# A change to a kernel

A Trainium2 kernel in Tile. Each change is traced through the code before it is run; then its result is given, and at the end why.

## The inputs

From the reference program:

~~~python
D_MODEL = 1024
BATCH = 1
SEQ = 512
DEPTH = 2
HEAD_DIM = 64
N_HEADS = D_MODEL // HEAD_DIM
BRANCH_WIDTH = N_HEADS * HEAD_DIM
N_MIXERS = 2
DILATED_PAIRS = ((128, 1), (512, 4), (2048, 16))
N_DIL_GROUPS = len(DILATED_PAIRS)
T5_BUCKETS = 32
T5_MAX_DISTANCE = 1024
GRID_W = 64
NA_ROWS = 8
NA_COLS = 16
NA_COL_BLOCK = 16
NA_SLAB = NA_COL_BLOCK + NA_COLS
RMS_EPS = 1e-6
NEG_INF = -1e30
N_A_LAYERS = (DEPTH + N_MIXERS - 1) // N_MIXERS
N_B_LAYERS = DEPTH // N_MIXERS
A_IN_COLS = N_DIL_GROUPS * 3 * BRANCH_WIDTH + BRANCH_WIDTH
B_IN_COLS = 4 * BRANCH_WIDTH
kernel_name = "hybrid_dilated_neighbourhood_encoder"
_drawn_inputs = setup_inputs
def setup_inputs(seed: int = 0) -> dict:
    key = jax.random.key(seed)
    ks = jax.random.split(key, 13)
    f32 = jnp.float32
    x = jax.random.normal(ks[0], (BATCH, SEQ, D_MODEL), f32)
    norm_gain = 1.0 + 0.02 * jax.random.normal(ks[1], (DEPTH, D_MODEL), f32)
    a_w_in = jax.random.normal(ks[2], (N_A_LAYERS, D_MODEL, A_IN_COLS), f32) * D_MODEL ** -0.5
    a_w_out = jax.random.normal(ks[3], (N_A_LAYERS, BRANCH_WIDTH, D_MODEL), f32) * BRANCH_WIDTH ** -0.5
    a_q_gain = 1.0 + 0.02 * jax.random.normal(ks[4], (N_A_LAYERS, N_DIL_GROUPS, HEAD_DIM), f32)
    a_k_gain = 1.0 + 0.02 * jax.random.normal(ks[5], (N_A_LAYERS, N_DIL_GROUPS, HEAD_DIM), f32)
    t5_bias = 0.1 * jax.random.normal(ks[6], (N_DIL_GROUPS * N_HEADS, T5_BUCKETS), f32)
    b_w_in = jax.random.normal(ks[7], (N_B_LAYERS, D_MODEL, B_IN_COLS), f32) * D_MODEL ** -0.5
    b_w_out = jax.random.normal(ks[8], (N_B_LAYERS, BRANCH_WIDTH, D_MODEL), f32) * BRANCH_WIDTH ** -0.5
    b_q_gain = 1.0 + 0.02 * jax.random.normal(ks[9], (N_B_LAYERS, HEAD_DIM), f32)
    b_k_gain = 1.0 + 0.02 * jax.random.normal(ks[10], (N_B_LAYERS, HEAD_DIM), f32)
    b_rpb = 0.1 * jax.random.normal(ks[11], (N_B_LAYERS, N_HEADS, 2 * NA_ROWS - 1, 2 * NA_COLS - 1), f32)
    return {"x": x, "norm_gain": norm_gain, "a_w_in": a_w_in, "a_w_out": a_w_out,
            "a_q_gain": a_q_gain, "a_k_gain": a_k_gain, "t5_bias": t5_bias,
            "b_w_in": b_w_in, "b_w_out": b_w_out, "b_q_gain": b_q_gain,
            "b_k_gain": b_k_gain, "b_rpb": b_rpb}
def setup_inputs(seed=0):
    import zlib
    import numpy as np
    out = dict(_drawn_inputs(seed))
    spreads = {}
    factors = {'norm_gain': 8.0,
     'a_q_gain': 8.0,
     'a_k_gain': 8.0,
     't5_bias': 8.0,
     'b_q_gain': 8.0,
     'b_k_gain': 8.0,
     'b_rpb': 7.248}
    for name, (base, spread) in spreads.items():
        noise = np.random.default_rng([zlib.crc32(name.encode()), seed]).standard_normal(out[name].shape)
        drawn = base * np.exp(spread * noise) if base else spread * noise
        out[name] = __import__('jax').numpy.asarray(drawn.astype(out[name].dtype))
    for name, factor in factors.items():
        out[name] = (out[name] * factor).astype(out[name].dtype)
    return out
~~~

## The kernel

This version passes the check below. Parts that the changes do not touch are left out, as marked.

~~~python
import math
from contextlib import ExitStack
from functools import partial
from itertools import chain, cycle, islice
import numpy as np
import concourse.bass as bass
import concourse.tile as tile
from concourse import mybir
from concourse.masks import make_identity
from concourse._compat import with_exitstack
F32 = mybir.dt.float32
F32R = mybir.dt.float32r
# ... lines 13 to 16 left out
PSUM = bass.MemoryType.PSUM
DRAM = bass.MemoryType.DRAM
P = 128
S = 512
D = 1024
DH = 64
NHC = 8
KT = 8
EPS = 1e-6
SCALE = DH ** -0.5
BIG = 1e30
EXT = S + 64
# ... lines 29 to 31 left out
PB = 4
# ... lines 33 to 52 left out
):
# ... lines 54 to 58 left out
    wk = ctx.enter_context(tc.tile_pool(name="wk", bufs=2))
    ps_acc = ctx.enter_context(tc.tile_pool(name="ps_acc", bufs=4, space=PSUM))
    ps_side = ctx.enter_context(tc.tile_pool(name="ps_side", bufs=4, space=PSUM))
    dr = ctx.enter_context(tc.tile_pool(name="dr", bufs=1, space=DRAM))
    def sb(t, off, dims):
        return bass.AP(t.tensor, t.offset + off, [t.ap[0]] + dims)
    mid_rc = lambda t: sb(t, 64, [[128, 3], [1, 8], [8, 16]])
    edge_rc = lambda t: sb(t, 0, [[448, 2], [1, 8], [8, 8]])
    mid_q = lambda t: sb(t, 0, [[128, 3], [16, 8], [1, 16]])
    edge_q = lambda t: sb(t, 384, [[64, 2], [8, 8], [1, 8]])
    mid_o = lambda t: sb(t, 64, [[128, 3], [16, 8], [1, 16]])
    edge_o = lambda t: sb(t, 0, [[448, 2], [8, 8], [1, 8]])
# ... lines 71 to 74 left out
    def bank(name):
        return ps_side.tile([P, 512], F32, tag="side", name=name)
# ... lines 77 to 80 left out
    one = cp.tile([P, 1], F32, name="one")
# ... lines 82 to 87 left out
    y_d = dr.tile([P, NHC, S], F32, name="y_d")
# ... lines 89 to 99 left out
        for _ in range(3):
# ... lines 101 to 108 left out
    turn, pool = [0], [[2, 5]]
# ... lines 110 to 118 left out
    class Raw:
        def __init__(self, off, cols):
            self.off, self.cols, self.first, self.last, self.tile = off, cols, None, None, None
        def used(self, at):
            self.first = at if self.first is None else min(self.first, at)
            self.last = at if self.last is None else max(self.last, at)
    class Plan:
        def __init__(self):
            self.jobs, self.raws, self.sums = [], [], {}
        def raw(self, off, cols=1024):
            self.raws.append(Raw(off, cols))
            return self.raws[-1]
        def use(self, raw, n):
            step = 384 if n == 384 else 512
            for c in range(0, raw.cols, step):
                raw.used(len(self.jobs))
                self.jobs.append((raw, c, step, min(n, step)))
        def plain(self, off, n, ks):
            per = 1024 // n
            for k in range(0, ks, per):
                m = min(per, ks - k)
                self.use(self.raw(off + k * n, m * n), n)
        def sum(self, at, dst, a, b, eng):
            for raw in (dst, a, b):
                raw.used(at)
            self.sums.setdefault(at, []).append(lambda: eng.tensor_add(home(dst), a.tile, b.tile))
        def add(self, at, dst, off):
            dst.used(at)
            src = lambda: w[:, off : off + dst.cols]
            self.sums.setdefault(at, []).append(
                lambda: nc.gpsimd.dma_start(dst.tile, src(), accum_op=ALU.add)
            )
        def mixed(self, hc):
            b, j = hc * A_HC, len(self.jobs)
            b11, b21, b12, b22 = ([self.raw(b + 2048 * n + 1024 * i) for i in range(2)] for n in range(4))
# ... lines 154 to 167 stand in the diff
                due = max(0, raw.first - (0 if raw.off is None else ahead(raw)))
                if len(free) == SLOTS:
                    due = max(due, free.pop(0) + 1)
                assert due <= raw.first, (due, raw.first)
                free.append(raw.last)
                free.sort()
                at.setdefault(due, []).append(raw)
            return at
# ... lines 176 to 179 left out
    for hc in range(1, NHC):
        plan.mixed(hc)
    plan.plain((NHC - 1) * A_HC + 1024 * KT, 128, KT)
    plan.plain((NHC - 1) * A_HC + 1152 * KT, 128, KT)
    mixed_jobs = len(plan.jobs)
    def outs(b):
# ... lines 186 to 188 left out
    outs(A_OUT)
    for hc in range(NHC):
        plan.plain(B_IN + hc * B_HC, 384, KT)
        plan.plain(B_IN + hc * B_HC + 384 * KT, 128, KT)
    outs(B_OUT)
    def lead(raw):
        return 4 if raw.first < start_jobs else 12 if raw.first < mixed_jobs else 6
# ... lines 196 to 200 left out
    def load(raw):
# ... lines 202 to 204 left out
        dst, src = raw.tile[:, : raw.cols], w[:, raw.off : raw.off + raw.cols]
        if not begun:
            nc.sync.dma_start(dst[:, :512], src[:, :512])
            begun.append(load_x(1, 2))
            dst, src = dst[:, 512:], src[:, 512:]
# ... lines 210 to 214 left out
        for at, (raw, c, step, n) in enumerate(plan.jobs):
# ... lines 216 to 228 left out
    clock = [0.0]
    stamp = {("qk", -1): 0, ("w", -1): 0}
    stamp |= {("yb", -i, "y"): 0 for i in (1, 2, 3)}
    def matmul(o, l, r, share=1, **kw):
        cols = max(r.free_size() / 2.4, l.free_size() / 1.2)
        clock[0] += (cols if r.dtype == F32R else r.free_size() * 4 / 2.4 * l.free_size() / P) / share
        nc.tensor.matmul(o, l, r, **kw)
    def transpose(o, i):
        clock[0] += 109
        nc.tensor.transpose(o, i, ident)
# ... lines 239 to 242 left out
    def mm3_heads(os, lh, ll, rh, rl, last):
        for n, (l, r) in enumerate(((lh, rh), (lh, rl), (ll, rh))):
            for hd in range(2):
                hs = slice(64 * hd, 64 * hd + 64)
                matmul(os[hd], l(hs), r(hs), share=2, start=(n == 0), stop=(last and n == 2))
    timers = []
    def later_on(delay, job):
        timers.append((clock[0] + delay, job))
        timers.sort(key=lambda t: t[0])
# ... lines 252 to 258 left out
    def product(acc, stat, open_, evac, guard=None):
        if open_:
            acc += [ps_acc.tile([P, 512], F32, tag="acc", name="acc") for _ in range(2)]
# ... lines 262 to 273 left out
        acc = {i: ps_acc.tile([P, 512], F32, tag="acc", name="acc") for i in range(4)}
# ... lines 275 to 289 left out
    def project_t(acc):
        acc.append(ps_acc.tile([P, 512], F32, tag="acc", name="acc"))
# ... lines 292 to 295 left out
    def squares(v, ss, i, ns, on_act=True):
# ... lines 297 to 301 left out
        nc.vector.tensor_reduce(
            ss[:, i * ns : (i + 1) * ns], sq.rearrange("p (a b) -> p a b", b=64), axis=AX.X, op=ALU.add
        )
    later = []
    def head_norm(raw, ss, ns, held):
        rs = wk.tile([P, 32], F32, tag="rs", name="rs")
        rsqrt(nc.vector, rs[:, : 4 * ns], ss[:, : 4 * ns], 4 * ns, 1.0 / DH)
        def scale():
            for i in range(4):
# ... lines 311 to 313 left out
                if held:
                    tc.keep_in_program_order(m)
        if held:
            later.append(scale)
        else:
            scale()
    def transpose4(raw, c):
        tp = bank("tp")
# ... lines 322 to 335 stand in the diff
        pa = bank("pa")
        for t in range(4):
            matmul(pa[:, P * t : P * t + P], rs_n[:, t : t + 1].to_broadcast([P, P]), ident, start=True, stop=True)
# ... lines 339 to 341 left out
    pq = wk.tile([P, 4096], F32, tag="pt", name="pt", bufs=1)
    x_all = pq.rearrange("p (k t) -> p k t", k=KT)
    def load_x(k0, k1):
        nc.sync.dma_start(x_all[:, k0:k1, :], xt[:, k0:k1, :])
# ... lines 346 to 355 left out
    busy = bank("busy")
    for _ in range(9):
# ... lines 358 to 363 left out
    for i, (a, b) in enumerate(((0, 3), (1, 4), (2, 5), (6, 7))):
# ... lines 365 to 387 left out
    def mix():
        x11, x12, x21, x22 = (x_all[:, k : k + KH, t : t + H] for t in (0, H) for k in (0, KH))
        t = wk.tile([P, 2, KH, H], F32, tag="tr", name="mixed", bufs=1)
        a, b = t[:, 0], t[:, 1]
        def put(n, src, eng):
            nc.scalar.copy(mix_h[:, n], src)
            eng.tensor_sub(mix_l[:, n], src, mix_h[:, n].bitcast(F32))
# ... lines 395 to 410 left out
        oh = wk.tile([32, 896], F32, tag="k12", name="oh", bufs=1)
# ... lines 412 to 432 left out
    st = {}
    rk = wk.tile([P, 4096], F32, tag="rawk", name="rawk", bufs=1)
    def part(n, cols=512):
# ... lines 436 to 444 left out
        return wk.tile([P, 4, 512], F32, tag="rawq", name="rawq", bufs=1)
    def sums():
        return wk.tile([P, 32], F32, tag="ss", name="ss")
    def project_qk(n, ns, key, hc, guard, first=False, **kw):
        box = []
        def evac(i, acc):
            if not box:
                box.append(raw_q() if key == "rawq" else part(0) if key == "rawk" else raw_b(hc, n))
                box.append(sums())
            raw, ss = box
            dst, src = raw[:, i, :], acc[:, :n]
            if first:
                nc.scalar.copy(dst, src)
                return
            nc.scalar.activation(dst, src, AF.Copy, scale=rs_n[:, i : i + 1])
            squares(raw[:, i, : ns * 64], ss, i, ns, key != "raw")
        tile_of = lambda hn: lambda k, i: hn[:, k, P * i : P * (i + 1)]
        yield from project(tile_of(hn_h), tile_of(hn_l), n, evac, guard, **kw)
        raw, ss = box
        if first:
            st["first"] = raw, ss
            stamp["first",] = clock[0]
            return
        normed(raw, ss, ns, key, hc)
    def normed(raw, ss, ns, key, hc):
        head_norm(raw, ss, ns, key == "raw")
        st[key, hc] = raw
        stamp[key, hc] = clock[0]
    def first_out():
        raw, ss = st.pop("first")
# ... lines 475 to 478 left out
        normed(raw, ss, 8, "rawq", 0)
    def gate_a(hc):
        acc = []
# ... lines 482 to 488 stand in the diff
        acc = []
# ... lines 490 to 497 stand in the diff
        if hc == 0:
            yield from project_qk(512, 8, "rawq", hc, None, first=True, need="na")
            yield from project_qk(512, 4, "rawk", hc, ("rs", "a"), after=renorm)
            yield ("mix",)
            return
        kv, a, b, c, box = part(hc), [], [], [], [sums(), sums()]
        hn = lambda k0, t0: lambda k: (t[:, k0 + k, t0 : t0 + H] for t in (hn_h, hn_l))
        mixed = lambda n: lambda k: (t[:, n, k, :] for t in (mix_h, mix_l))
        def keep(i, acc):
            nc.scalar.copy(kv[:, 2 + i, :], acc)
        def put11(i, acc):
            nc.scalar.copy(kv[:, i, :], acc)
# ... lines 510 to 525 left out
            t = kv[:, 2 + i, :]
            nc.vector.tensor_add(t, t, acc)
            squares(t[:, :256], box[0], 2 + i, 4)
# ... lines 529 to 534 stand in the diff
        yield from product(b, mixed(1), True, put_u)
# ... lines 536 to 552 stand in the diff
            tp = transpose4(raw, g * P)
            nc.scalar.activation(k12[:, g, :], tp, AF.Copy, scale=gk[:, g + 1 : g + 2])
# ... lines 555 to 573 stand in the diff
            yield
        stamp["q", hc] = 0
        st["q", hc] = q0h, q0l, q12, k0h, k0l
    def v_a(hc):
        yield "wait", ("vt", hc), 2500
        vt = st.pop(("vt", hc))
        tp = bank("tp")
        for i in range(4):
            transpose(tp[:, i * P : (i + 1) * P], vt[:, i * P : (i + 1) * P])
        st["v0"] = wk.tile([P, 2, 4, P], F32, tag="k12", name="v0", bufs=1)[:, 0]
        nc.scalar.copy(st["v0"], tp.rearrange("p (i c) -> p i c", i=4))
        yield
    def put_k(parts, g):
        for dh, _, src in parts:
            nc.scalar.activation(dh, src, AF.Copy, scale=gk[:, g : g + 1])
        for dh, dl, src in parts:
            nc.vector.scalar_tensor_tensor(
                dl, src, gk[:, g : g + 1], dh.bitcast(F32), op0=ALU.mult, op1=ALU.subtract
            )
    def side_by_side(o, mms, first=True):
        for i, (d, v, r) in enumerate(mms):
            for hd in range(2):
                hs = slice(64 * hd, 64 * hd + 64)
                matmul(d(o[hs]), v(hs), r(hd), start=(first and i == 0), stop=(i == len(mms) - 1))
    def gated(hc, gt, eg):
        st["gate", hc] = gt, silu(gt, eg)
        chores.append(st["gate", hc][1])
        stamp["gate", hc] = clock[0]
    def silu(gt, eg):
        for c in range(0, S, S // 2):
            g, e = gt[:, c : c + S // 2], eg[:, c : c + S // 2]
            i = nc.vector.scalar_tensor_tensor(g, e, 1.0, g, op0=ALU.add, op1=ALU.mult)
            tc.keep_in_program_order(i)
            yield
    def normalise(pr, mn):
        nc.vector.reciprocal(mn[:, 3:4], mn[:, 2:3])
        nc.scalar.activation(pr, pr, AF.Copy, scale=mn[:, 3:4])
    def put_y(hc, o, permuted, last):
        gt, rest = st.pop(("gate", hc))
        for _ in rest:
            pass
        if last and permuted:
            for c in range(4):
                q = slice(P * c, P * c + P)
                of = lambda t: t.rearrange("p (s x) -> p s x", x=16)[:, :, 4 * c : 4 * c + 4]
                nc.vector.tensor_mul(of(gt), of(gt), of(o))
                src = gt.rearrange("p (t ja x) -> p x ja t", t=4, ja=8)[:, 4 * c : 4 * c + 4]
                h, l = (t[:, hc, q].rearrange("p (x ja t) -> p x ja t", x=4, ja=8) for t in (st["y_h"], st["y_l"]))
# ... lines 622 to 650 stand in the diff
        stamp["ya", hc, "y"] = 0
    def bias_a(hc):
        e0 = wk.tile([P, 2, 256], F32, tag="e0", name="e0", bufs=1)
        e12 = wk.tile([P, 4, 224], F32, tag="e12", name="e12", bufs=1)
        for hd in range(2):
            h = 2 * hc + hd
            nc.sync.dma_start(
                e0[:, hd, :],
                bass.AP(l0_d.tensor, l0_d.offset + h * 1600 + 127, [[400, 4], [-4, 32], [1, 256]]),
            )
            for g in range(2):
                nc.sync.dma_start(
                    e12[:, 2 * hd + g, :],
                    bass.AP(l12_d.tensor, l12_d.offset + h * 512 + 256 * g + 31, [[0, 4], [-1, 32], [1, 224]]),
                )
        return e0, e12
    def bias_b(hc):
        e = wk.tile([P, 2, 384], F32, tag="k12" if hc % 2 else "e12", name="eb", bufs=1)
        for hd in range(2):
# ... lines 670 to 674 left out
            for i, st in enumerate((120, 56)):
# ... lines 676 to 680 left out
    class turner:
        def __init__(self, run):
            self.run, self.left = run, 4
            self.t = wk.tile([P, 2048], F32, tag="tr", name="tr", bufs=1)
        def put(self, src, n, off):
            dst = sb(self.t, off, [[32, n // P], [self.run, 4], [1, 32]])
            nc.vector.transpose(dst, src[:, :n].rearrange("p (i b k) -> p i b k", b=4, k=32))
        def send(self, dst, wait, pace, key=None):
            run = self.run
            d = dr.tile([4, P, run], F32, tag="td", name="td", bufs=2)
            place = dst.rearrange("p (a x) -> p a x", a=4)
            def write(b):
                tc.keep_in_program_order(nc.sync.dma_start(d[b], self.t[:, b * run : b * run + run]))
            def read(b):
                src = d[b].rearrange("(a k) x -> k a x", a=4)
                tc.keep_in_program_order(nc.sync.dma_start(place[32 * b : 32 * b + 32], src))
                self.left -= 1
                if key and not self.left:
                    stamp[key] = clock[0]
# ... lines 700 to 724 stand in the diff
                cs, n = (64, 192) if t == 0 else (0, 192) if t == 3 else (0, 256)
                tiles.append((t, [bank("log") for _ in range(2)], cs, n))
            for t, lgs, cs, n in tiles:
                ks = slice(P * t + cs, P * t + cs + n)
                qs = slice(P * t, P * t + P)
                mm3_heads(
                    [lg[:, cs : cs + n] for lg in lgs],
                    lambda hs: q0h[hs, qs], lambda hs: q0l[hs, qs],
                    lambda hs: k0h[hs, ks], lambda hs: k0l[hs, ks], False,
                )
# ... lines 735 to 747 stand in the diff
                            )
            return [
                (hd, t, *minima(hd, t, lgs[hd], cs, n)) for t, lgs, cs, n in tiles for hd in range(2)
            ]
        def minima(hd, t, lg, cs, n):
# ... lines 753 to 761 stand in the diff
                in1=e0[:, hd, cs : cs + n],
                scale=1.0,
                scalar=3.0e38,
                op0=ALU.add,
                op1=ALU.min,
                accum_out=mn[:, 0:1],
            )
            v = lambda t_: t_[:, 256:512].rearrange("p (g c) -> p g c", g=2)
            nc.vector.tensor_tensor_reduce(
                out=v(pr),
# ... lines 772 to 774 left out
                scalar=mn[:, 0:1],
                op0=ALU.add,
                op1=ALU.min,
                accum_out=mn[:, 1:2],
            )
            return pr, pr[:, cs:512], mn
# ... lines 781 to 847 stand in the diff
                    exponents(row, mn)
                    normalise(row, mn)
                yield 4000
                for hd, t, pr, _, _ in held:
                    turn_p(hd, t, pr)
                    yield
            yield from v_a(hc)
            yield "wait", ("gate", hc), 500
# ... lines 856 to 861 stand in the diff
        def pump(until=None):
            while True:
                tick()
                if until is not None and until in stamp:
                    return
                if wait[0] is not None:
                    key, delay = wait[0]
                    if key not in stamp:
                        assert until is None, (key, until)
                        return
                    due[0] = max(due[0], stamp[key] + delay)
                    wait[0] = None
                if until is None and clock[0] < due[0]:
                    return
                v = next(side, "end")
                if v == "end":
                    assert until is None or until in stamp, until
                    return
                if isinstance(v, tuple):
                    wait[0] = v[1:]
                else:
                    due[0] = clock[0] + (next(gap[0]) if v is None else v)
# ... lines 884 to 888 left out
    def out_product(key, sink):
        acc = {}
        def step(k, tiles):
            h, l = next(wsteps)
            for i, f in enumerate(tiles):
                c = slice(P * i, P * i + P)
                mm3(acc[f], h[:, c], l[:, c], st["y_h"][:, k, :], st["y_l"][:, k, :], k == 0, k == KT - 1)
                if k == KT - 1:
                    sink(f, acc[f])
                yield
        for f in range(4):
            acc[f] = ps_acc.tile([P, 512], F32, tag="acc", name="acc")
# ... lines 901 to 912 left out
        acc[7] = ps_acc.tile([P, 512], F32, tag="acc", name="acc")
# ... lines 914 to 939 left out
    def main_b(hc):
        yield from project_qk(384, 4, "raw", hc, ("qk", hc - 1) if hc else ("rs", "b"))
        acc = []
# ... lines 943 to 945 left out
        gt = wk.tile([P, S], F32, name="gt", **third)
# ... lines 947 to 953 left out
    def side_b(hc):
        if hc >= 2 and far(hc - 2):
            yield "wait", ("raw", hc), 1500
# ... lines 957 to 961 left out
        yield "wait", ("raw", hc), 12000 if hc < NHC - 1 else 11000
        raw = st.pop(("raw", hc))
        e = st.pop(("e", hc))
        qh = wk.tile([P, 512], F32R, tag="q0h", name="qh", bufs=1)
        ql = wk.tile([P, 512], F32R, tag="q0l", name="ql", bufs=1)
        kh = wk.tile([P, EXT], F32R, tag="k0h", name="kh", bufs=1)[:, :S]
        kl = wk.tile([P, EXT], F32R, tag="k0l", name="kl", bufs=1)[:, :S]
        tp = transpose4(raw, 0)
        for src, dst in ((mid_rc(tp), mid_q(qh)), (edge_rc(tp), edge_q(qh))):
            nc.scalar.copy(dst, src)
        for src, h, l in (
            (mid_rc(tp), mid_q(qh), mid_q(ql)),
            (edge_rc(tp), edge_q(qh), edge_q(ql)),
        ):
            nc.vector.tensor_sub(l, src, h.bitcast(F32))
        yield 2500 if hc < NHC - 1 else 2000
        tp = transpose4(raw, P)
# ... lines 979 to 981 left out
        pt, turners = pq[:, 2048 * (hc % 2) : 2048 * (hc % 2) + 2048], []
        at = lambda a, hd, i: 448 * a + 224 * hd + 32 * i
        def scores(u):
            lgs = [bank("log") for _ in range(2)]
            for b in (2 * u, 2 * u + 1):
                if b < 3:
                    m = lambda t_, hs: t_[hs, P * b : P * b + 256]
                else:
                    m = lambda t_, hs: sb(t_[hs], 0, [[384, 2], [1, P]])
                qs = slice(P * b, P * b + P)
                o = 256 * (b % 2)
                mm3_heads(
                    [lg[:, o : o + 256] for lg in lgs],
                    lambda hs: qh[hs, qs], lambda hs: ql[hs, qs], lambda hs: m(kh, hs), lambda hs: m(kl, hs), True,
                )
            return [(hd, u, softmax(hd, u, lgs[hd])) for hd in range(2)]
        def softmax(hd, u, lg):
            pr = wk.tile([P, 512], F32, tag="p", name="p", bufs=PB)
            for b in (2 * u, 2 * u + 1):
                mn = wk.tile([P, 4], F32, tag="mn", name="mn", bufs=4)
# ... lines 1002 to 1008 left out
                for rows, c in parts:
                    nc.vector.tensor_tensor_reduce(
# ... lines 1011 to 1015 left out
                        op0=ALU.add,
                        op1=ALU.min,
                        accum_out=mn[rows, 0:1],
                    )
                nc.scalar.activation(
                    pr[:, o : o + n], pr[:, o : o + n], AF.Exp, bias=mn[:, 0:1], scale=-1.0, accum_out=mn[:, 2:3]
                )
                normalise(pr[:, o : o + n], mn)
            return pr
        def turn_p(hd, u, pr):
            tp = bank("tp")
            n = 4 if u == 0 else 3
            for i in range(n):
                transpose(tp[:, i * P : (i + 1) * P], pr[:, i * P : (i + 1) * P])
            dst = sb(pt, at(0, hd, 4 * u), [[32, n], [448, 4], [1, 32]])
            nc.vector.tensor_copy(dst, tp[:, : n * P].rearrange("p (i a r) -> p i a r", i=n, a=4))
        def weigh():
            assert not any(t.left for t in turners)
            o = bank("o")
            mms = []
            for d, n, m, i, a in (
                (64, 128, 0, 0, 0), (0, 64, 0, 6, 0), (192, 256, 2, 3, 0), (448, 64, 3, 6, 2),
                (64, 256, 1, 1, 0), (320, 128, 3, 5, 0),
            ):
                q = [[32, min(n // 32, 4)], [1, 32]]
                p = [[448, min(n // 32, 4)], [1, 32]]
                if n == 256:
                    q, p = [[P, 2]] + q, [[32, 2]] + p
                mms.append((
                    lambda t_, d=d, q=q: sb(t_, d, q),
                    lambda hs, m=m: raw[:, m, 256 + hs.start : 256 + hs.stop],
                    lambda hd, p=p, i=i, a=a: sb(pt, at(a, hd, i), p),
                ))
            side_by_side(o, mms)
            return o
        held = []
        for u in range(2):
            held += scores(u)
            yield 1200 if u == 0 else 2400
        if far(hc):
            turned = turner(448)
            turners.append(turned)
            for hd, u, pr in held:
                turned.put(pr, 512 if u == 0 else 384, 224 * hd + 128 * u)
            later_on(9000, partial(turned.send, pt[:, :1792], 9500, 1200))
            pending.append(lambda: put_y(hc, weigh(), False, False))
            return
        for args in held:
            turn_p(*args)
            yield 1000
        if hc == NHC - 1:
            stamp["yb", "turned"] = 0
        put_y(hc, weigh(), False, hc == NHC - 1)
        yield
    def main():
        for hc in range(NHC):
            yield from main_a(hc)
        yield from out_product("ya", sink_a)
        gap[0] = cycle((500, 500, 800))
        for hc in range(2):
            st["e", hc] = bias_b(hc)
        for hc in range(NHC):
            yield from main_b(hc)
        yield from out_product("yb", sink_b)
    def side():
        for k in range(KT):
            norm(0, k, x_all[:, k, :])
            if k:
                square_a(k - 1)
# ... lines 1085 to 1091 stand in the diff
        scale_x()
        stamp["xn",] = 0
        yield 2000
        yield from mix()
        stamp["mix",] = 0
        yield "wait", ("first",), 500
# ... lines 1098 to 1100 left out
        st["e", 0] = bias_a(0)
        yield from q_a(0)
        for hc in range(NHC):
# ... lines 1104 to 1108 left out
        stamp["ya", KT - 1, "y"] = 0
        yield "wait", ("x", KT - 1), 800
# ... lines 1111 to 1114 left out
        row_scale(row_sums(st.pop("ssq")))
        stamp["rs", "b"] = 0
        yield 5000
        st["rs_half"] = wk.tile([P, 2, S], F32, tag="q12", name="rs_half", bufs=1)[:, 0]
        nc.scalar.mul(st["rs_half"], spread(), 0.5)
        stamp["rs", "all"] = 0
        for hc in range(NHC):
# ... lines 1122 to 1137 left out
    for base, n, mid, dil, step in ((0, 384, 191, 1, 1), (384, 256, 127, 4, 1), (640, 256, 127, 4, 4)):
# ... lines 1139 to 1145 left out
def _layout(x, norm_gain, a_w_in, a_w_out, a_q_gain, a_k_gain, t5_bias,
# ... lines 1147 to 1149 left out
    wa, wao = f(a_w_in)[0].reshape(KT, P, -1), f(a_w_out)[0].reshape(KT, P, D)
    wb, wbo = f(b_w_in)[0].reshape(KT, P, -1), f(b_w_out)[0].reshape(KT, P, D)
    def outs(w):
        k = KT - 1
        blk = (w[:k, :, :512], w[:k, :, 512:896], w[k:, :, :512], w[k:, :, 512:896], w[:, :, 896:])
        return [b.transpose(1, 0, 2).reshape(P, -1) for b in blk]
    def cols(w, starts):
        blk = np.concatenate([w[:, :, s : s + P] for s in starts], axis=2)
        return blk.transpose(1, 0, 2).reshape(P, -1)
    parts = []
    for hc in range(NHC):
        c = lambda g, i: (3 * g + i) * D + P * hc
        parts.append(cols(wa, [c(1, 1), c(2, 1), c(1, 2), c(2, 2)]))
        parts.append(cols(wa, [c(0, 0), c(1, 0), c(2, 0), c(0, 1)]))
        parts.append(cols(wa, [c(0, 2)]))
        parts.append(cols(wa, [9 * D + P * hc]))
    parts += outs(wao)
    for hc in range(NHC):
        parts.append(cols(wb, [i * D + P * hc for i in range(3)]))
        parts.append(cols(wb, [3 * D + P * hc]))
    parts += outs(wbo)
    w = np.concatenate(parts, axis=1)
    hg = np.concatenate([f(a_q_gain)[0], f(a_k_gain)[0], f(b_q_gain), f(b_k_gain)]).T
    hg = np.concatenate([hg, hg])
    rt = f(b_rpb)[0].transpose(0, 2, 1)
# ... lines 1175 to 1181 stand in the diff
def kernel(**inputs):
    import concourse.bacc as _bacc
    from concourse.bass_utils import run_bass_kernel_spmd as _run
    nc = _bacc.Bacc("TRN2", target_bir_lowering=False, num_devices=1)
    arrays, args = {}, []
    for name, a in zip(_NAMES, _layout(**inputs)):
        a = np.ascontiguousarray(a)
        arrays[f"in_{name}"] = a
        args.append(nc.dram_tensor(f"in_{name}", a.shape, mybir.dt.from_np(a.dtype), kind="ExternalInput").ap())
    args.append(nc.dram_tensor("out_0", (D, S), F32, kind="ExternalOutput").ap())
# ... lines 1192 to 1195 left out
    o = o.T.reshape(64, 8, D).transpose(1, 0, 2)[np.argsort(_GRID_ROWS)]
    return np.ascontiguousarray(o).reshape(1, S, D)
~~~

## The check

Each version is built for the chip and then run in the instruction-level simulator with its race detector on. The run must end, and the outputs must be finite and agree with the reference within bounds. A version can fail by a data race, a semaphore race, a deadlock, NaN or inf, wrong values, a read of memory that it has not written, or a refusal by the build. The simulator fills memory that was never written with NaN and refuses most reads of bytes that still belong to an earlier tile. Tile gives a tile its slot at its first write; tiles of one tag take their slots in the order in which the code first writes them, while other ready work may be reordered; a deadlock over slots is found when the kernel is built.

## Change 1, to the kernel above

~~~diff
--- before.py
+++ after.py
@@ -154,14 +154,16 @@
             gate = self.raw(b - A_HC + 1152 * KT)
             v = self.raw(b - A_HC + 1024 * KT)
             t2 = [self.raw(None) for _ in range(2)]
-            for part in (b11, gate, b21, b11, t2, b22, b12, v, t2):
+            late = hc == 1
+            order = (b11, gate, b21, b11, t2, b22, b12, v, t2) if late else (b11, gate, b21, v, b11, t2, b22, b12, t2)
+            for part in order:
                 for raw in part if isinstance(part, list) else [part]:
                     self.use(raw, 128 if raw in (gate, v) else 512)
             for i in range(2):
-                self.add(j + 2 + 2 * i, b11[i], b12[i].off)
-                self.sum(j + 9 + 2 * i, t2[i], b11[i], b22[i], nc.gpsimd)
+                self.add(j + (2 if late else 3) + 2 * i, b11[i], b12[i].off)
+                self.sum(j + (9 if late else 11) + 2 * i, t2[i], b11[i], b22[i], nc.vector)
                 self.add(j + 15 + 2 * i, b12[i], b22[i].off)
-                self.add(j + 17 + 2 * i, t2[i], b21[i].off)
+                self.add(j + (17 if late else 19) + 2 * i, t2[i], b21[i].off)
         def loads(self, ahead):
             at, free = {}, []
             for raw in sorted(self.raws, key=lambda r: r.first):
@@ -322,14 +324,10 @@
         for i in range(4):
             transpose(tp[:, i * P : (i + 1) * P], raw[:, i, c : c + P])
         return tp
-    def to_tjr(t):
-        return t.rearrange("p (j t r) -> p t j r", t=4, j=4)
-    def to_trj(t):
-        return t.rearrange("p (j s) -> p s j", j=4)
-    def trj(t):
-        return t.rearrange("p (s j) -> p s j", j=4)
-    def tjr(t):
+    def by_class(t):
         return t.rearrange("p (t j r) -> p t j r", t=4, j=4)
+    def by_place(t):
+        return t.rearrange("p (t r j) -> p t j r", t=4, j=4)
     ng = cp.tile([P, 2, KT], F32, name="ng")
     rs_n = cp.tile([P, 4], F32, name="rs_n")
     def spread():
@@ -482,7 +480,7 @@
         yield from project_t(acc)
         gt = wk.tile([P, S], F32, tag="gt", name="gt", bufs=2)
         eg = wk.tile([P, S], F32, tag="eg", name="eg", bufs=1)
-        nc.scalar.mul(tjr(gt), to_tjr(acc[0]), 0.5)
+        nc.scalar.mul(gt, acc[0], 0.5)
         nc.scalar.activation(eg, gt, AF.Tanh)
         gated(hc, gt, eg)
     def v0_a(hc):
@@ -490,8 +488,8 @@
         yield from project_t(acc)
         home = "q12" if hc < NHC - 1 else "tr"
         vt = wk.tile([P, 1024], F32, tag=home, name="vt", bufs=1)
-        nc.scalar.copy(trj(vt[:, 64:EXT]), to_trj(acc[0]))
-        nc.gpsimd.tensor_copy(vt[:, 0:64], vt[:, EXT - 64 : EXT])
+        nc.scalar.copy(by_place(vt[:, 64:EXT]), by_class(acc[0]))
+        nc.scalar.copy(vt[:, 0:64], vt[:, EXT - 64 : EXT])
         st["vt", hc] = vt
         stamp["vt", hc] = clock[0]
     def main_a(hc):
@@ -529,6 +527,9 @@
         yield from product(a, hn(0, 0), True, keep, ("w", hc - 2))
         yield from gate_a(hc - 1)
         yield from product(a, hn(KH, 0), False, put11)
+        if hc > 1:
+            yield "scored", hc - 1
+            yield from v0_a(hc - 1)
         yield "q", hc - 1
         box.append(raw_q())
         yield from product(c, mixed(0), True, put_v)
@@ -536,17 +537,19 @@
         yield from product(c, mixed(3), False, put12)
         yield from product(b, mixed(2), False, put22)
         normed(box[2], box[1], 8, "rawq", hc)
-        yield from v0_a(hc - 1)
+        if hc == 1:
+            yield from v0_a(hc - 1)
         yield from product(b, hn(KH, H), False, put21)
         if hc == NHC - 1:
             st["y_h"] = big.tile([P, KT, S], F32R, tag="yh", name="y_h")
             st["y_l"] = big.tile([P, KT, S], F32R, tag="yl", name="y_l")
         normed(kv, box[0], 4, "rawk", hc)
         if hc == NHC - 1:
+            yield ("back",)
             yield from v0_a(hc)
             yield from gate_a(hc)
     def k_a(hc):
-        yield "wait", ("rawk", hc), 10000
+        yield "wait", ("rawk", hc), 14000 if hc == 0 else 12500 if hc == NHC - 1 else 10000
         k12 = wk.tile([P, 2, 512], F32, tag="k12", name="k12", bufs=1)
         raw = st.pop(("rawk", hc))
         for g in range(2):
@@ -555,19 +558,21 @@
             yield
         st["k12", hc] = k12, raw[:, :, 256:]
     def q_a(hc):
-        yield "wait", ("rawq", hc), 9000
+        yield "wait", ("rawq", hc), 9000 if hc else 17000
         raw = st.pop(("rawq", hc))
         q0h = wk.tile([P, 512], F32R, tag="q0h", name="q0h", bufs=1)
         q0l = wk.tile([P, 512], F32R, tag="q0l", name="q0l", bufs=1)
         k0h = wk.tile([P, EXT], F32R, tag="k0h", name="k0h", bufs=1)
         k0l = wk.tile([P, EXT], F32R, tag="k0l", name="k0l", bufs=1)
         q12 = wk.tile([P, 2, 512], F32, tag="q12", name="q12", bufs=1)
-        tp = transpose4(raw, 3 * P)
-        put_k([(trj(k0h[:, 64:EXT]), trj(k0l[:, 64:EXT]), to_trj(tp))], 0)
+        tp = bank("tp")
+        for i in range(4):
+            transpose(tp[:, i * P : i * P + P].rearrange("p (r j) -> p j r", j=4), raw[:, i, 3 * P :])
+        put_k([(k0h[:, 64:EXT], k0l[:, 64:EXT], tp)], 0)
         yield
         tp = transpose4(raw, 0)
-        nc.scalar.copy(tjr(q0h), to_tjr(tp))
-        nc.vector.tensor_sub(tjr(q0l), to_tjr(tp), tjr(q0h.bitcast(F32)))
+        nc.scalar.copy(q0h, tp)
+        nc.vector.tensor_sub(q0l, tp, q0h.bitcast(F32))
         yield
         for g in range(2):
             nc.scalar.copy(q12[:, g, :], transpose4(raw, P + P * g))
@@ -622,29 +627,24 @@
                 nc.scalar.copy(h, src)
                 nc.vector.tensor_sub(l, src, h.bitcast(F32))
             return
-        if permuted and hc < NHC - 2:
-            nc.vector.tensor_mul(gt, gt, o)
-            send = lambda: tc.keep_in_program_order(nc.sync.dma_start(y_d[:, hc, :], gt))
-            later_on(3000, send)
-            stamp["w", hc] = 0
-            return
-        h, l, src = st["y_h"][:, hc, :], st["y_l"][:, hc, :], gt
-        if permuted:
-            nc.vector.tensor_mul(gt, gt, o)
-            src = gt.rearrange("p (t ja x) -> p x ja t", t=4, ja=8)
-            h, l = (t.rearrange("p (x ja t) -> p x ja t", t=4, ja=8) for t in (h, l))
-        else:
-            for grid, line in ((mid_rc, mid_o), (edge_rc, edge_o)):
-                nc.vector.tensor_mul(grid(gt), grid(gt), line(o))
-        nc.scalar.copy(h, src)
-        (nc.vector if last else nc.gpsimd).tensor_sub(l, src, h.bitcast(F32))
-        stamp["ya" if permuted else "yb", hc, "y"] = 0
+        h, l = st["y_h"][:, hc, :], st["y_l"][:, hc, :]
+        for grid, line in ((mid_rc, mid_o), (edge_rc, edge_o)):
+            nc.vector.tensor_mul(grid(gt), grid(gt), line(o))
+        nc.scalar.copy(h, gt)
+        (nc.vector if last else nc.gpsimd).tensor_sub(l, gt, h.bitcast(F32))
+        stamp["yb", hc, "y"] = 0
+    def weighed(hc, o):
+        gt, rest = st.pop(("gate", hc))
+        for _ in rest:
+            pass
+        nc.vector.tensor_mul(gt, gt, o)
+        return gt
     def y_back(hcs, tag):
         t = wk.tile([P, 4, S], F32, tag=tag, name="yr", bufs=1)
         nc.sync.dma_start(t[:, : len(hcs), :], y_d[:, hcs[0] : hcs[-1] + 1, :])
         return t
-    def y_split(t, j, hc):
-        src = t[:, j, :].rearrange("p (t ja x) -> p x ja t", t=4, ja=8)
+    def y_split(t, hc):
+        src = t.rearrange("p (t ja x) -> p x ja t", t=4, ja=8)
         h, l = (u[:, hc, :].rearrange("p (x ja t) -> p x ja t", x=16, ja=8) for u in (st["y_h"], st["y_l"]))
         nc.scalar.copy(h, src)
         (nc.vector if hc % 2 else nc.gpsimd).tensor_sub(l, src, h.bitcast(F32))
@@ -700,25 +700,28 @@
             for b in range(4):
                 later_on(pace * b, partial(write, b))
                 later_on(wait + pace * b, partial(read, b))
-        def move(self, dst, pace, key):
-            run = self.run
-            place = dst.rearrange("p (a x) -> p a x", a=4)
-            def step(n):
-                for b in range(4):
-                    a = (b + n) % 4
-                    src = self.t[32 * a : 32 * a + 32, b * run : b * run + run]
-                    tc.keep_in_program_order(nc.sync.dma_start(place[32 * b : 32 * b + 32, a, :], src))
-                self.left -= 1
-                if not self.left:
-                    stamp[key] = clock[0]
-            for n in range(4):
-                later_on(pace * n, partial(step, n))
     def attn_a(hc):
         e0, e12 = st.pop(("e", hc))
         q0h, q0l, q12, k0h, k0l = st.pop(("q", hc))
         k12, v12 = st.pop(("k12", hc))
-        pts, turners = [pq], []
-        at = lambda t, a, hd, i: 2048 * (t // 2) + 512 * a + 256 * hd + 128 * (t % 2) + 32 * i
+        last = hc == NHC - 1
+        t0 = pq if last else wk.tile([P, 2048], F32, tag="tr", name="pt0", bufs=1)
+        run = 1024 if last else 512
+        moved = []
+        at = lambda t, hd: 32 * (4 * hd + t)
+        def turn(hd, t, pr, n):
+            dst = sb(pq, at(t, hd) + 256 * (4 - n), [[256, n], [1024, 4], [1, 32]])
+            src = pr[:, 512 - P * n : 512]
+            nc.vector.transpose(dst, src.rearrange("p (i b k) -> p i b k", b=4, k=32))
+        def move(n):
+            place = t0.rearrange("p (a x) -> p a x", a=4)
+            for b in range(4):
+                a = (b + n) % 4
+                src = pq[32 * a : 32 * a + 32, 1024 * b : 1024 * b + 512]
+                tc.keep_in_program_order(nc.sync.dma_start(place[32 * b : 32 * b + 32, a, :], src))
+            moved.append(n)
+            if len(moved) == 4:
+                stamp["pt", hc] = clock[0]
         def scores(u):
             tiles = []
             for t in (2 * u, 2 * u + 1):
@@ -735,13 +738,13 @@
             for t, lgs, cs, n in tiles:
                 for g in range(2):
                     for j in range(4):
-                        c = P * j + 32 * t
+                        c = P * t + 32 * j
                         for hd in range(2):
                             hs = slice(64 * hd, 64 * hd + 64)
                             matmul(
                                 lgs[hd][32 * j : 32 * j + 32, 256 + P * g : 384 + P * g],
                                 q12[hs, g, c : c + 32],
-                                k12[hs, g, P * j : P * j + P],
+                                by_class(k12[hs, g, :])[:, :, j],
                                 share=2,
                                 start=False,
                                 stop=(g == 1),
@@ -753,9 +756,9 @@
             pr = wk.tile([P, 512], F32, tag="p", name="p", bufs=PB)
             mn = wk.tile([P, 4], F32, tag="mn", name="mn", bufs=4)
             if t == 0:
-                nc.gpsimd.memset(pr[:, 0:64], 0.0)
+                nc.vector.memset(pr[:, 0:64], 0.0)
             if t == 3:
-                nc.gpsimd.memset(pr[:, 192:256], BIG)
+                nc.vector.memset(pr[:, 192:256], BIG)
             nc.vector.tensor_tensor_reduce(
                 out=pr[:, cs : cs + n],
                 in0=lg[:, cs : cs + n],
@@ -781,67 +784,37 @@
         def exponents(row, mn):
             nc.scalar.activation(row, row, AF.Exp, bias=mn[:, 1:2], scale=-1.0, accum_out=mn[:, 2:3])
         def turn_p(hd, t, pr):
-            tp = bank("tp")
-            for i in range(4):
+            turn(hd, t, pr, 2)
+            tp = bank("tp")[:, :256]
+            for i in range(2):
                 transpose(tp[:, i * P : (i + 1) * P], pr[:, i * P : (i + 1) * P])
-            dst = sb(pts[0], at(t, 0, hd, 0), [[32, 4], [512, 4], [1, 32]])
-            nc.vector.tensor_copy(dst, tp.rearrange("p (i a r) -> p i a r", i=4, a=4))
+            dst = sb(pq, at(t, hd), [[256, 2], [1024, 4], [1, 32]])
+            nc.vector.tensor_copy(dst, tp.rearrange("p (i a r) -> p i a r", i=2, a=4))
         def weigh():
-            assert not any(t.left for t in turners)
             o, v0 = bank("o"), st.pop("v0")
             mms = []
             for g in range(2):
-                for j in range(4):
-                    c = P * g
-                    mms.append((
-                        lambda t_, j=j: sb(t_, 32 * j, [[256, 2], [P, 2], [1, 32]]),
-                        lambda hs, j=j, c=c: v12[:, j, c + hs.start : c + hs.stop],
-                        lambda hd, g=g, j=j: sb(pts[0], at(0, j, hd, 2 + g), [[2048, 2], [128, 2], [1, 32]]),
-                    ))
+                for b in range(4):
+                    for j in range(4):
+                        own = slice(32 * j, 32 * j + 32)
+                        c, d = P * g, 1024 * b + 256 * (2 + g)
+                        mms.append((
+                            lambda t_, j=j: sb(t_, 32 * j, [[P, 4], [1, 32]]),
+                            lambda hs, own=own, b=b, c=c: v12[own, b, c + hs.start : c + hs.stop],
+                            lambda hd, own=own, d=d: pq[own, d + at(0, hd) : d + at(0, hd) + P],
+                        ))
             for i in range(4):
-                (t0, i0), (t1, i1) = ((i - 1, 1), (i, 0)) if i else ((0, 0), (3, 1))
+                (ta, ia), (tb, ib) = ((i - 1, 1), (i, 0)) if i else ((0, 0), (3, 1))
                 mms.append((
-                    lambda t_, d=P * t0, n=P * (t1 - t0): sb(t_, d, [[n, 2], [32, 4], [1, 32]]),
+                    lambda t_, d=P * ta, n=P * (tb - ta): sb(t_, d, [[n, 2], [32, 4], [1, 32]]),
                     lambda hs, i=i: v0[:, i, hs],
-                    lambda hd, t0=t0, i0=i0, n=at(t1, 0, 0, i1) - at(t0, 0, 0, i0): sb(
-                        pts[0], at(t0, 0, hd, i0), [[n, 2], [512, 4], [1, 32]]
+                    lambda hd, ta=ta, ia=ia, n=256 * (ib - ia) + 32 * (tb - ta): sb(
+                        t0, at(ta, hd) + 256 * ia, [[n, 2], [run, 4], [1, 32]]
                     ),
                 ))
             side_by_side(o, mms)
             return o
-        if hc < NHC - 1:
-            for u in range(2):
-                turned = turner(512)
-                turners.append(turned)
-                def finish(turned, hd, t, pr, row, mn):
-                    normalise(row, mn)
-                    turned.put(pr, 512, 256 * hd + 128 * (t % 2))
-                for n, (hd, t, pr, row, mn) in enumerate(scores(u)):
-                    later_on(1300 * n, partial(exponents, row, mn))
-                    later_on(1300 * n + 1300, partial(finish, turned, hd, t, pr, row, mn))
-                key = ("pt", hc, u)
-                later_on(10000, partial(turned.move, pq[:, 2048 * u : 2048 * u + 2048], 1500, key))
-                yield 9500
-            if hc + 1 < NHC:
-                st["e", hc + 1] = bias_a(hc + 1)
-            yield from v_a(hc)
-            yield from q_a(hc + 1)
-            yield "wait", ("pt", hc, 1), 6000
-            if hc < NHC - 2:
-                put_y(hc, weigh(), True, False)
-                yield
-                return
-            back = y_back(range(4), "tr")
-            yield "wait", ("rawk", hc + 1), 0
-            put_y(hc, weigh(), True, False)
-            for n in range(4):
-                y_split(back, n, n)
-            yield "wait", ("q", hc + 1), 0
-            back = y_back(range(4, NHC - 2), "rawq")
-            yield 4000
-            for n in range(4, NHC - 2):
-                y_split(back, n - 4, n)
-        else:
+        if last:
             for u in range(2):
                 held = scores(u)
                 for _, _, _, row, mn in held:
@@ -856,6 +829,42 @@
             stamp["ya", "turned"] = 0
             put_y(hc, weigh(), True, True)
             yield
+            return
+        def finish(hd, t, pr, row, mn):
+            normalise(row, mn)
+            turn(hd, t, pr, 4)
+        for u in range(2):
+            for n, (hd, t, pr, row, mn) in enumerate(scores(u)):
+                later_on(1300 * n, partial(exponents, row, mn))
+                later_on(1300 * n + 1300, partial(finish, hd, t, pr, row, mn))
+            if u:
+                stamp["scored", hc] = 0
+                for n in range(4):
+                    later_on(8500 + 1000 * n, partial(move, n))
+            yield 9500
+        st["e", hc + 1] = bias_a(hc + 1)
+        yield from v_a(hc)
+        yield from q_a(hc + 1)
+        yield "wait", ("pt", hc), 6000
+        yield "wait", ("gate", hc), 4000
+        gt = weighed(hc, weigh())
+        if hc < NHC - 2:
+            send = lambda: tc.keep_in_program_order(nc.sync.dma_start(y_d[:, hc, :], gt))
+            later_on(3000, send)
+            stamp["w", hc] = 0
+            yield
+            return
+        back = y_back(range(4), "tr")
+        stamp["back",] = 0
+        yield "wait", ("rawk", hc + 1), 0
+        y_split(gt, hc)
+        for n in range(4):
+            y_split(back[:, n, :], n)
+        yield "wait", ("q", hc + 1), 0
+        back = y_back(range(4, NHC - 2), "rawq")
+        yield 4000
+        for n in range(4, NHC - 2):
+            y_split(back[:, n - 4, :], n)
     pending = []
     def run(main, side):
         due, wait = [0.0], [None]
@@ -1085,7 +1094,7 @@
             stamp["na", k] = 0
             yield 1000
         square_a(KT - 1)
-        yield 3000
+        yield 8000
         row_scale(row_sums(st.pop("ssq")))
         yield 3000
         stamp["rs", "a"] = 0
@@ -1175,7 +1184,7 @@
     rpb = np.stack([rt[:, :, 7 - r + _GRID_ROWS] for r in _GRID_ROWS], axis=1).reshape(P, 248)
     oh, mask = _constants()
     norm_gain = norm_gain.reshape(2, KT, P).transpose(2, 0, 1)
-    xt = x[0].reshape(P, 4, KT, P).transpose(3, 2, 1, 0).reshape(P, KT, S)
+    xt = x[0].reshape(4, 32, 4, KT, P).transpose(4, 3, 0, 2, 1).reshape(P, KT, S)
     xg = x[0].reshape(8, 64, KT, P)[_GRID_ROWS].transpose(3, 2, 1, 0).reshape(P, KT, S)
     return [xt, xg, w, norm_gain, hg, t5_bias.T, rpb, oh, mask]
 _NAMES = ["xt", "xg", "w", "norm_gain", "head_gain", "t5t", "rpb", "onehot", "maskc"]
~~~

### Trace

1. Hunks in order.
- `Plan.mixed`: for hc>1, `v` moves to fourth place; add and sum indices shift; the `t2` sum moves from GpSimd to VectorE.
- View helpers: `by_class` and `by_place` replace four views.
- `gate_a`: flat copy from PSUM.
- `v0_a`: `vt` is written through `by_place`; the wrap copy moves to ScalarE.
- `main_a`: `v0_a(hc-1)` moves earlier behind a "scored" guard; a "back" guard is added.
- `k_a`, `q_a`: delays change; the k0 transpose writes PSUM through `rearrange("p (r j) -> p j r", j=4)`.
- `put_y`, `weighed`, `y_split`: the permuted branch is split out.
- `turner.move` is removed; `attn_a` gains `t0` (tag "tr"), `turn` and `move`.
- `scores`: `c = P*t + 32*j`; strided k12 operand.
- memsets move to VectorE.
- `turn_p` and `weigh`: new `pq` layout; matmuls over 32 partitions into bank "o".
- New tail of `attn_a`; one delay in `side`; new token order of `xt`.

2. Weight plan. Each block raw gives 2 jobs (1024/512); `gate` and `v` give 2 each (step 512). For hc>1: b11 at j..j+3, gate 4-5, b21 6-9, v 10-11, b11 12-15, t2 16-19, b22 20-23, b12 24-27, t2 28-31.
- Adds into b11 at j+3 and j+5 come at or after the first uses (0-1 and 2-3) and before 12.
- Sums at 11 and 13 come before t2's uses at 16 and 18.
- Adds into b12 at 15 and 17 come before 24.
- Adds into t2 at 19 and 21 follow the first uses at 16-17 and 18-19, and precede 28.

`main_a` consumes product, gate, product, v0, then five products, which matches. For hc=1 the order and indices equal the old ones. The slot assertion depends on `SLOTS`, which is left out.

3. Token order. The old column was r·128+p for token 4p+r. The new column is t·128+j·32+r for token 128t+4r+j. That equals the old `tjr` view, so flat copies for the gate and q0 are right. `by_place(vt)` puts element (t,j,r) at t·128+4r+j, the natural order. The wrap copy of 64 columns is SBUF to SBUF on ScalarE, which is legal.

4. The k0 transpose. Does the stepped PSUM output land correctly? Input row j·32+r goes to column 4r+j, the natural token order, so the flat `put_k` is consistent. `tp` is fp32. The Trainium skill, "PSUM — Partial Sum Buffer", gives the pairing fault for 1- and 2-byte transposes only, so each 4-byte element keeps its address. The output stays within one bank.

5. Scores. Queries of class j in block t sit at columns 128t+32j. `by_class(k12)[:, :, j]` gives keys (t', r), at index 32t'+r, the same order as the old class slice. The bias `e12` still lines up.

6. `turn` with n=4 writes `pq` at 256i+1024b+32(4hd+t)+k. The largest offset is 768+3072+224+31=4095, in bounds. Eight calls (hd,t) cover all 4096 columns. After the 32×32 block transpose, partition block a is the query class and b is the key block.
- `move(n)` reads `pq[32a:, 1024b : 1024b+512]`, which is i=0 and 1, and writes `place[32b:, a, :]`.
- Over n=0..3 all 16 pairs (a,b) are written, so `t0` is full.
- The last `finish` of u=1 is timed at 5200 and the first `move` at 8500, so the writers are traced first and Tile orders the DMAs after them.

7. The group-0 read of `t0`, with run=512. For i=0 the second step is n=256+96=352, giving at most 128+352+1536+31=2047, in bounds. For i=2, ta=1, ia=1 and n=-224, giving 416 then 192 for hd=1. For the last chunk `turn_p` writes i=0,1 fully transposed at stride 1024, and `turn(…,2)` writes i=2,3 at +512. These match `run=1024`. The values close.

8. Tag "tr" slots (bufs=1). `pt0` is first written by `move` and last read in `weigh`. For hc=6, `y_back(…, "tr")` follows `weighed`. `vt` for hc=7 follows `("back",)`. `back` is read by `y_split` after "rawk" is stamped, which happens before `v0_a(7)`. Tag "q12": for hc>1 the "scored" guard puts `vt` after the score matmuls that read `q12`. No slot cycle shows in the printed lines.

9. The dilated matmuls in `weigh`. Each has `lhsT = v12[own, b, …]` of shape 32×64 and `rhs = pq[own, …]` of shape 32×128, both starting at partition 32j. The contraction is over key r of class j in block b, which is arithmetically right. The output is `sb(o[hs], 32*j, [[P,4],[1,32]])`. Tracing the order in `side_by_side` for g=0, b=0:
- j=0: hd0 writes partitions 0-63 with start, then hd1 writes 64-127 with start. Both use row tile 0.
- j=1: row tile 32, hd0 writes partitions 0-63 of the same bank `o`.
- j=2 and j=3: row tiles 64 and 96, same bank, same quadrants.

Only the first matmul in each pair of quadrants carries `start`, and the four column sets are disjoint. So the written-bits give overwrite at b=0 and accumulation afterwards, and the sums are right.

10. Is bank `o` guarded between row tiles? The old code contracted over all 128 partitions, so every write came from one row tile and queue order was enough. Now consecutive matmuls come from four different row tiles into one bank and quadrant.
- The Trainium skill, "TensorE: Matmul & The Clock Gate", states that matmuls on distinct row groups run concurrently, starting about 4 ns apart.
- The PSUM page states that different row tiles may not access one bank together, and that disjoint columns do not help. It measured a collision error at 4 or more columns per matmul; these write 128.
- Tile gives two TensorE writes queue order only. `weigh` takes a single `bank("o")`, and `side_by_side` has no wait.
- For contrast, `mm3_heads` gives each row tile its own `os[hd]`, and `scores` uses `lgs[hd]`.

No printed line separates the j=0 hd0 write from the j=1 hd0 write. The four full-height group-0 matmuls then follow row tile 96 directly in the same bank.

11. Remaining places. The VectorE memsets of `pr` and the `t2` sum are SBUF operands at partition 0 and tracked by Tile. `pt0` is 8 KiB in a tag that already held `[P, 2048]` fp32, so space does not grow. `weighed` waits on `("gate", hc)` before popping.

12. Weighing. Layouts, bounds, plan indices and slots close, apart from the unseen `SLOTS` assertion. The open fault is in step 10: TensorE writes from different row tiles into bank `o` with nothing ordering them. It is present on every schedule, first in `weigh` for hc=0. A refusal at build of the strided transpose output is possible, but no printed line supports it. The forecast is a PSUM bank conflict, reported as a data race.

Verdict before the run: it fails with a data race (chance of passing: 27 in 100).

### Result

The version failed with a data race.

~~~text
PsumBankConflict: PSUM bank conflict (core 0): PE WRITE(o_1416) and the earlier PE WRITE(o_1416) both use PSUM bank 7, partitions 0-31, and nothing orders them: the earlier instruction is PE instruction #579 and engine PE is only synchronized with PE instructions through #545. PSUM collision: two Tensor Engine matmuls from different row tiles (stationary operands at SBUF partitions 0 and 32, tiling mode 32x64) write the same PSUM bank quadrant (partitions 0-63 and 0-63) without ordering. The PE array runs different row tiles of one tiling mode concurrently; on trn2 this is NRT error 1004 (PSUM_COLLISION) at 4 or more fp32 columns per matmul and silently wrong sums at 1-2 columns.
Prior Instruction I-1417 :  PE Matmult wait:S[DVE_49]>=188 out=[dt.float32@o_1416_set:[[512, 64], [128, 4], [1, 32]]] in=[dt.float32@pt_98_set+512:[[4096, 32], [1, 128]], dt.float32@rawk_158_set+256:[[4096, 32], [1, 64]]] start_tensor_calc=True stop_tensor_calc=False tile_size=(32, 64) tile_position=(0, 0) 
Current Instruction I-1419 :  PE Matmult out=[dt.float32@o_1416_set+32:[[512, 64], [128, 4], [1, 32]]] in=[dt.float32@pt_98_set+131584:[[4096, 32], [1, 128]], dt.float32@rawk_158_set+131328:[[4096, 32], [1, 64]]] start_tensor_calc=False stop_tensor_calc=False tile_size=(32, 64) tile_position=(32, 0) 
~~~

## Trying a fix

Step 10 found it. I-1417 (row tile 0, class j=0) and I-1419 (row tile 32, j=1) both write `o_1416`, bank 7, partitions 0-63, unordered. A repair must give each row tile its own bank, joined in SBUF; this keeps the unmoved `pq` groups.

~~~diff
--- before.py
+++ after.py
@@ -792,10 +792,11 @@
             nc.vector.tensor_copy(dst, tp.rearrange("p (i a r) -> p i a r", i=2, a=4))
         def weigh():
-            o, v0 = bank("o"), st.pop("v0")
-            mms = []
-            for g in range(2):
-                for b in range(4):
-                    for j in range(4):
-                        own = slice(32 * j, 32 * j + 32)
+            v0 = st.pop("v0")
+            total = wk.tile([P, 512], F32, tag="p", name="total", bufs=PB)
+            for j in range(4):
+                own = slice(32 * j, 32 * j + 32)
+                mms = []
+                for g in range(2):
+                    for b in range(4):
                         c, d = P * g, 1024 * b + 256 * (2 + g)
                         mms.append((
@@ -804,5 +805,9 @@
                             lambda hd, own=own, d=d: pq[own, d + at(0, hd) : d + at(0, hd) + P],
                         ))
-            for i in range(4):
+                o = bank("o")
+                side_by_side(o, mms)
+                nc.scalar.copy(sb(total, 32 * j, [[P, 4], [1, 32]]), sb(o, 32 * j, [[P, 4], [1, 32]]))
+            o, mms = bank("o"), []
+            for i in (0, 2, 1, 3):
                 (ta, ia), (tb, ib) = ((i - 1, 1), (i, 0)) if i else ((0, 0), (3, 1))
                 mms.append((
@@ -814,5 +819,6 @@
                 ))
             side_by_side(o, mms)
-            return o
+            nc.vector.tensor_add(total, total, o)
+            return total
         if last:
             for u in range(2):
~~~

Each class now writes its own live bank, and the fifth `bank("o")` can reuse a slot only after its copy out, so no two row tiles share a bank unordered. The order 0, 2, 1, 3 fills every column before accumulating. `total` borrows a `p` slot of the same size after the turns, so space does not grow. The remaining risk is a fault later in the run, in the new moves or the guards of `tr` and `q12`, which the early stop hid. Chance of passing: 77 in 100.

The patched version passed the check.

The pass bears out the cause, and the patch cures it: each row tile has its own PSUM tile, and the group-0 sums fill a fifth. The tag has four slots, so that fifth tile reuses a bank whose earlier tile has been read out. The word "must" in the try is too strong: a wait between the writes of different row tiles to one bank and quadrant would order them too. No run tested the 0, 2, 1, 3 order alone, and the patched version was not run on a chip. The patch adds four ScalarE copies and a VectorE add to each call of `weigh`.

## Why change 1 failed

The rule comes from the Trainium skill, "PSUM — Partial Sum Buffer": different row tiles of one tiling mode may not write one bank and quadrant without ordering. Before the change `v12[:, j, ...]` spanned all 128 partitions, a single row tile, so queue order was enough for the one `bank("o")`.

On a chip the failing version is harmed: 4×32 = 128 fp32 columns per matmul is above the 4 at which the page measured error 1004.

The trace in hindsight. Step 10 decided it. It counts four full-height group-0 matmuls where `side_by_side` issues two for each of the four entries, eight in all. The passing run settles two doubts: the build accepted the strided transpose output of step 4, and the `SLOTS` assertion of step 2, which rested on left-out lines, held. Step 8 also rested on left-out guard handling, and no slot deadlock arose. The side remark of step 10, full-height matmuls directly behind row tile 96 in the same bank, is not tested by the patched version, which puts them in a bank of their own.

To carry over. When a change narrows a matmul's contraction to partition slices such as `slice(32 * j, 32 * j + 32)`, list row tile, bank and quadrant for consecutive matmuls. Writes from different row tiles of one tiling mode to the same bank and quadrant need separate PSUM tiles, or a wait or an explicit drain between them, even with disjoint columns.
